# A change to a kernel

A Trainium2 kernel in raw Bass. Each change is traced through the code before it is run; then its result is given, and at the end why.

## The inputs

From the reference program:

~~~python
D_MODEL = 2048
BATCH = 1
SEQ = 128
DEPTH = 1
DEC_BATCH = 1
DEC_SEQ = 256
PAST_LEN = 128
GRID_W = 64
HEAD_DIM = 128
D_MIX = D_MODEL
D_ATTN = D_MIX // 2
D_CONV = D_MIX - D_ATTN
N_HEADS = D_ATTN // HEAD_DIM
N_KV_HEADS = 2
GQA_GROUP = N_HEADS // N_KV_HEADS
D_KV = N_KV_HEADS * HEAD_DIM
CONV_WIDTH = 3
N_EXPERTS = 16
EC_CAPACITY_FACTOR = 2
D_FF_EXPERT = D_MODEL // 2
Q_BLOCK = 128
ROPE_THETA = 10000.0
RMS_EPS = 1e-6
D_IN_PROJ = D_ATTN + 2 * D_KV + 3 * D_CONV
N_MOD = 6
kernel_name = "hybrid_attn_shortconv_ec_moe_dit_step"
_drawn_inputs = setup_inputs
def setup_inputs(seed: int = 0) -> dict:
    key = jax.random.key(seed)
    ks = jax.random.split(key, 24)
    f32 = jnp.float32
    nrm = lambda k, shape, s: jax.random.normal(k, shape, f32) * s
    d_in_s = D_MODEL ** -0.5
    return {
        "x_prompt": nrm(ks[0], (BATCH, SEQ, D_MODEL), 1.0),
        "x_sample": nrm(ks[1], (DEC_BATCH, DEC_SEQ, D_MODEL), 1.0),
        "cache_k": nrm(ks[2], (DEC_BATCH, DEPTH, PAST_LEN, N_KV_HEADS, HEAD_DIM), 1.0),
        "cache_v": nrm(ks[3], (DEC_BATCH, DEPTH, PAST_LEN, N_KV_HEADS, HEAD_DIM), 1.0),
        "c": nrm(ks[4], (DEC_BATCH, D_MODEL), 1.0),
        "c_ctx": nrm(ks[5], (D_MODEL,), 1.0),
        "w_ada": nrm(ks[6], (DEPTH, D_MODEL, N_MOD * D_MODEL), 0.5 * d_in_s),
        "b_ada": nrm(ks[7], (DEPTH, N_MOD * D_MODEL), 0.02),
        "g_norm1": 1.0 + nrm(ks[8], (DEPTH, D_MODEL), 0.02),
        "w_in": nrm(ks[9], (DEPTH, D_MODEL, D_IN_PROJ), d_in_s),
        "g_q": 1.0 + nrm(ks[10], (DEPTH, HEAD_DIM), 0.02),
        "g_k": 1.0 + nrm(ks[11], (DEPTH, HEAD_DIM), 0.02),
        "conv_w": nrm(ks[12], (DEPTH, CONV_WIDTH, D_CONV), CONV_WIDTH ** -0.5),
        "g_attn_out": 1.0 + nrm(ks[13], (DEPTH, D_ATTN), 0.02),
        "g_conv_out": 1.0 + nrm(ks[14], (DEPTH, D_CONV), 0.02),
        "w_out": nrm(ks[15], (DEPTH, D_MIX, D_MODEL), D_MIX ** -0.5),
        "g_norm2": 1.0 + nrm(ks[16], (DEPTH, D_MODEL), 0.02),
        "w_router": nrm(ks[17], (DEPTH, D_MODEL, N_EXPERTS), d_in_s),
        "w_gate": nrm(ks[18], (DEPTH, N_EXPERTS, D_MODEL, D_FF_EXPERT), d_in_s),
        "w_up": nrm(ks[19], (DEPTH, N_EXPERTS, D_MODEL, D_FF_EXPERT), d_in_s),
        "w_down": nrm(ks[20], (DEPTH, N_EXPERTS, D_FF_EXPERT, D_MODEL), D_FF_EXPERT ** -0.5),
    }
def setup_inputs(seed=0):
    import zlib
    import numpy as np
    out = dict(_drawn_inputs(seed))
    spreads = {}
    factors = {'g_norm1': 2.997, 'g_q': 8.0, 'g_attn_out': 8.0, 'g_conv_out': 8.0, 'g_norm2': 8.0}
    for name, (base, spread) in spreads.items():
        noise = np.random.default_rng([zlib.crc32(name.encode()), seed]).standard_normal(out[name].shape)
        drawn = base * np.exp(spread * noise) if base else spread * noise
        out[name] = __import__('jax').numpy.asarray(drawn.astype(out[name].dtype))
    for name, factor in factors.items():
        out[name] = (out[name] * factor).astype(out[name].dtype)
    return out
~~~

## The kernel

This version passes the check below. Parts that the changes do not touch are left out, as marked.

~~~python
from contextlib import ExitStack
import numpy as np
import concourse.bass as bass
from concourse import mybir
F32 = mybir.dt.float32
F32R = mybir.dt.float32r
ALU = mybir.AluOpType
ACT = mybir.ActivationFunctionType
AX_X = mybir.AxisListType.X
P = 128
D = 2048
KC = D // P
T_CTX, T_LAT = 128, 256
T = T_CTX + T_LAT
NT = T // P
HD = 128
# ... lines 17 to 22 left out
D_KV = NKV * HD
N_MOD = 6
NE = 16
FF = D // 2
FC = FF // P
CAP_CTX, CAP_LAT = 2 * T_CTX // NE, 2 * T_LAT // NE
CAP = CAP_CTX + CAP_LAT
PAIRS = NE // 2
ES = 64
# ... lines 32 to 36 left out
SLOT = 4096
BLK = 512
UC = 256
# ... lines 40 to 42 left out
BANK = 512
COLS = [(0, T_CTX), (T_CTX, T)]
EVENTS = 4 * (KC + 1)
EVENTS_FRONT = EVENTS - 4
C_ID, C_ROPE, C_IOTA = 0, P, P + 256
C_OFF = C_IOTA + ES
# ... lines 49 to 51 left out
MATS = [("g", 0), ("u", 0), ("g", 1), ("d", 0), ("u", 1), ("d", 1)]
PER_PAIR = 2 * len(MATS)
RING = 8
# ... lines 55 to 61 stand in the diff
def build(nc, x_prompt, x_sample, cache_k, cache_v, c, c_ctx, w_ada, b_ada, g_norm1, w_in, g_q, g_k, conv_w,
          g_attn_out, g_conv_out, w_out, g_norm2, w_router, w_gate, w_up, w_down, consts,
          y_prompt, y_sample, state_k, state_v):
    with ExitStack() as ctx:
        def sb(name, shape):
            return ctx.enter_context(nc.sbuf_tensor(name, shape, F32))
        def sem(name):
            return ctx.enter_context(nc.semaphore(name))
# ... lines 70 to 72 left out
        ring = sb("ring", [P, RING, SLOT])
# ... lines 74 to 98 left out
        y_rows = x_rows
# ... lines 100 to 102 left out
        at = [0]
# ... lines 104 to 120 left out
        at[0] = cu_at = KC * T - 3 * T
# ... lines 122 to 130 left out
        mod_rows = [late[:, 4 * T:4 * T + BANK], kv_flat[:, 0:BANK]]
        ada_buf = [ring[:, 7, 0:D], ring[:, 7, D:2 * D]]
        sq2, ssum2 = sq, ssum[0]
        ident = sb("ident", [P, P])
        iota_off = sb("iota", [P, ES + 1])
        iota, rank_off = iota_off[:, 0:ES], iota_off[:, ES:ES + 1]
        early = sb("early", [P, 32 * KC + KC * NE + P + 256])
        cond = early[:, 0:32 * KC].rearrange("p (k n) -> p k n", k=KC)
        wr = early[:, 32 * KC:32 * KC + KC * NE].rearrange("p (k e) -> p k e", k=KC)
        ones = early[:, 32 * KC + KC * NE:32 * KC + KC * NE + P]
# ... lines 141 to 146 stand in the diff
        shift_sum = mod_rows[0][:, KC * NE:KC * NE + NT * NE].rearrange("p (t e) -> p t e", t=NT)
        vecT = sb("vecT", [P, V_ALL])
# ... lines 149 to 155 left out
        def moe_piece(n):
            moe_at[0] += n
            assert moe_at[0] <= KC * T
            return hid[:, moe_at[0] - n:moe_at[0]]
        xs = moe_piece(KC * PW).rearrange("p (k s) -> p k s", k=KC)
# ... lines 161 to 167 stand in the diff
        lg_parts = rt[:, 0:T]
        RT = 64
# ... lines 170 to 177 left out
        bank = [psum[:, i, :] for i in range(8)]
# ... lines 179 to 184 left out
        h_hi, h_parts_ready = sem("h_hi"), sem("h_parts_ready")
        normed, mix_hi, mix_pool = sem("normed"), sem("mix_hi"), sem("mix_pool")
# ... lines 187 to 193 stand in the diff
        sq_ready, sq_added, sums_done = sem("sq_ready"), sem("sq_added"), sem("sums_done")
        var_ready, std_ready, inv_ready = sem("var_ready"), sem("std_ready"), sem("inv_ready")
# ... lines 196 to 209 left out
        logits_done, logits_out, logits_turned, shifted, exp2_done, aff_ready = sem("logits_done"), sem("logits_out"), sem("logits_turned"), sem("shifted"), sem("exp2_done"), sem("aff_ready")
        aff_turned, rank_ready, rank_turned, routed = sem("aff_turned"), sem("rank_ready"), sem("rank_turned"), sem("routed")
        rows_turned, rows_out = sem("rows_turned"), sem("rows_out")
        pick_ready, gathered, xs_ready, xs_scaled = sem("pick_ready"), sem("gathered"), sem("xs_ready"), sem("xs_scaled")
        give_ready, give_turned, giveT_ready = sem("give_ready"), sem("give_turned"), sem("giveT_ready")
        sil_ready, act_ready, act_turned, actT_ready = sem("sil_ready"), sem("act_ready"), sem("act_turned"), sem("actT_ready")
        y_out, y_last, sent, added = sem("y_out"), sem("y_last"), sem("sent"), sem("added")
        last_turned, last_out = sem("last_turned"), sem("last_out")
        dve_chain = sem("dve_chain")
        state_out, y_stored = sem("state_out"), sem("y_stored")
# ... lines 220 to 224 left out
        down_rows = w_down.rearrange("a e f d -> (a e f) d")
# ... lines 226 to 228 left out
        U_QKV = 2 * o_b // UC
        U_CONV = 2 * 3 * D_CONV // UC
        U_OUT = 2 * D // UC
# ... lines 232 to 239 stand in the diff
            def link(self, ins):
                self.n += 1
                ins.then_inc(self.s, 1)
                self.eng.wait_ge(self.s, self.n)
        block = ctx.enter_context(nc.Block())
        @block.sync
        def _(sp):
            for n in range(NT):
                src = x_prompt[0] if n == 0 else x_sample[0, (n - 1) * P:n * P, :]
                sp.dma_start(x_rows[:, n, :], src).then_inc(x_in[n], 16)
            sp.wait_ge(small_in, 16 * 11)
            for n in range(4):
                sp.dma_start(ring[:, n, :], ada_rows[n * P:(n + 1) * P, 0:SLOT]).then_inc(w_landed[n], 16)
            with sp.Fori(1, N_ADA1 // 4) as i:
                for n in range(4):
                    sp.wait_ge(w_used, 4 * i + (n - 3))
                    sp.dma_start(ring[:, n, :], ada_rows[bass.ds(i * 4 * P + n * P, P), 0:SLOT]).then_inc(w_landed[n], 16)
            def unit_load(u, src, half, col, more=0):
                if u >= RAW:
                    sp.wait_ge(lo_ready, more + (u - RAW + 1))
                elif u == RAW - 1:
                    sp.wait_ge(w_used, N_ADA1 - 2)
                elif u == 0:
                    sp.wait_ge(w_used, N_ADA1 - 3)
                sp.dma_start(raw_unit(u).rearrange("p (k n) -> p k n", n=UC), src[:, 8 * half:8 * half + 8, bass.ds(col, UC)])\
                    .then_inc(raw_landed[u % RAW], 16)
            def perm_move(m):
                sp.wait_ge(mod_rows_out, m + 1)
# ... lines 268 to 273 left out
            def conv_loads(i):
                for j in range(6):
                    unit_load(U_QKV + j, in_rows, j % 2, i * UC + (o_u, o_c, o_b)[j // 2], 6 * i)
            with sp.Fori(0, 2) as i:
                conv_loads(i)
            perm_move(3)
            with sp.Fori(2, D_CONV // UC) as i:
                conv_loads(i)
# ... lines 282 to 289 stand in the diff
                else:
                    src = (gate_rows if what == "g" else up_rows)[bass.ds(pair * 2 * D + e * D + part * 1024, 1024), :]\
                        .rearrange("(p k) n -> p k n", k=8)
                rows = src.shape[1]
# ... lines 294 to 306 stand in the diff
                    sp.wait_ge(ada_free, 2 + 64)
                if slot == 0:
                    sp.wait_ge(lo_ready, U_ALL)
                if slot == 1:
                    sp.wait_ge(unit_used, U_ALL - 1)
                if slot == 2:
                    sp.wait_ge(unit_used, U_ALL)
                if slot == 3:
                    sp.wait_ge(sums_done, 4)
                expert_load(0, WIDE_AT.index(slot // 2 * 2), slot % 2)
            for j in range(HALF_FIRST):
                sp.wait_ge(half_used, j + 1)
                expert_load(0, j + WIDE, 0)
                sp.wait_ge(moe_used, j + 1)
                expert_load(0, j + WIDE, 1)
            for j in range(HALF_FIRST, PER_PAIR):
                sp.wait_ge(moe_used, j + 1)
                expert_load((j + WIDE) // PER_PAIR, (j + WIDE) % PER_PAIR)
            with sp.Fori(1, PAIRS - 1) as i:
# ... lines 326 to 351 stand in the diff
            nc.gpsimd.memset(cond, 0.0).then_inc(ada_free, 1)
            pool.wait_ge(w_used, N_ADA1 - 2)
# ... lines 354 to 368 left out
        def _(pe):
            def mm(out, lhsT, rhs, start, stop):
                return nc.tensor.matmul(out, lhsT, rhs, start=start, stop=stop, skip_group_check=True)
            pe.wait_ge(small_in, 16 * 11)
            nc.tensor.transpose(bank[1][:, 0:V_ALL], vec_rows, ident[0:V_ALL, 0:V_ALL])
            nc.tensor.transpose(bank[2][:, 0:N_MOD * KC], bias_rows, ident[0:N_MOD * KC, 0:N_MOD * KC]).then_inc(vec_turned, 1)
            def turn_groups(groups, src, banks, done, free):
                for g in groups:
                    free(g)
                    for j in range(4):
                        last = nc.tensor.transpose(banks[g % len(banks)][:, j * P:(j + 1) * P], src(g, j), ident[:, :])
                    last.then_inc(done, 1)
# ... lines 381 to 396 left out
            for k in range(N_ADA1):
# ... lines 398 to 401 left out
                if k == 4:
                    pe.wait_ge(ada_free, 2)
                    pe.wait_ge(sq_added, KC)
                    mm(bank[3][:, 0:T], ones, ssum1, True, True).then_inc(sums_done, 1)
# ... lines 406 to 408 left out
            def event(n):
                m, k = 2 + n // (KC + 1), n % (KC + 1)
                if k < KC:
                    t = KC * (m - 2) + k
                    if k == 0 and m > 2:
                        pe.wait_ge(mod_read, m)
                    pe.wait_ge(ada_landed[t % 2], 16 * (t // 2 + 1))
                    ada(bank[0], k, ada_buf[t % 2], k == 0).then_inc(ada_free, 1)
                else:
                    pe.wait_ge(mod_rows_out, m + 1)
                    turn_mod(bank[0], mod_rows[0])
# ... lines 420 to 423 left out
            for u in range(U_QKV):
                b, half = u // 2, u % 2
# ... lines 426 to 503 left out
            for s in range(U_CONV):
# ... lines 505 to 527 left out
                if s == 21:
                    pe.wait_ge(osq_added, 2 * NH)
                    mm(bank[3][:, 0:T], ones, ssum[0], True, True).then_inc(sums_done, 1)
# ... lines 531 to 537 left out
            for n in range(4):
                b, half = OUT_UNITS[n]
                u = U_QKV + U_CONV + n
                pe.wait_ge(lo_ready, u + 1)
                for j in range(2):
                    if n == 0:
                        pe.wait_ge(conv_out, 23 + j)
                    last = half_chunk(u, j, half, mixed, mix_wait if b == 0 and j == 0 else None, FIRST_BANKS[2 * b + j])
# ... lines 546 to 549 left out
                    if n == 0 and j == 0:
                        pe.wait_ge(csq_added, CCH)
                        mm(bank[4][:, 0:T], ones, ssum[1], True, True).then_inc(sums_done, 1)
# ... lines 553 to 563 left out
            def router(chunks):
                for k in chunks:
                    j = 32 * (k % 4)
                    pe.wait_ge(x1_ready, k + 1)
                    for n, (lo, hi) in enumerate(COLS):
                        last = mm(bank[5 + n][j:j + NE, lo:hi], wr_gain3[n][:, k, :], xT[:, k, lo:hi], k < 4, k >= KC - 4)
                return last
            for b in range(2, U_OUT // 2):
                out_half(b, 0)
                if b == 6:
                    pe.wait_ge(router_ready, 1)
# ... lines 575 to 610 stand in the diff
            last.then_inc(rank_turned, 1)
            def gather_quarter(q):
                for kk in range(4):
                    k = 4 * q + kk
                    for t in range(NT):
                        last = mm(bank[4 + q][:, kk * PW:(kk + 1) * PW], h2_rows[:, t, k * P:(k + 1) * P],
                                  pick[:, t * PW:(t + 1) * PW], t == 0, t == NT - 1)
                last.then_inc(gathered, 1)
            def gather(i):
# ... lines 620 to 627 stand in the diff
                    k = 8 * part + kk
                    for half in range(2):
                        off = kk % 4 * FF + half * BLK
                        last = mm(bank[0 if what == "g" else 1][ES * half:ES * half + ES, :],
                                  xs[:, k, e * ES:(e + 1) * ES], ring[:, slot + sub, off:off + BLK], k == 0, k == KC - 1)
                return last
            def down(slot, e, part):
                for j in range(4):
                    rows = actT[:, j * P + part * ES:j * P + (part + 1) * ES]
                    for c in range(4):
                        row = ES * (c % 2 ^ e)
                        off = j % 2 * D + c * BLK
# ... lines 640 to 652 stand in the diff
                for j in range(4):
                    last = nc.tensor.transpose(bank[4][:, j * P:(j + 1) * P], act[:, j * P:(j + 1) * P], ident[:, :])
                last.then_inc(act_turned, 1)
                pe.wait_ge(giveT_ready, 2 * i + 2)
                pe.wait_ge(actT_ready, 2 * i + (e + 1))
# ... lines 658 to 665 stand in the diff
                        if e == 0 and not first:
                            pe.wait_ge(xs_ready, 4 * i + 4)
                        if not start:
                            pe.wait_ge(sil_ready, 2 * i + e)
# ... lines 670 to 676 stand in the diff
                            pe.wait_ge(added, 16 * i)
# ... lines 678 to 694 stand in the diff
                    else:
                        for sub in range(2):
                            if first and q < 2:
# ... lines 698 to 703 stand in the diff
                            last = up_or_gate(slot, what, e, part, sub)
                            if first and q < HALF_FIRST and sub == 0:
                                last.then_inc(half_used, 1)
                    last.then_inc(moe_used, 1)
                    if q == 3:
                        if not first:
                            pe.wait_ge(y_out, 2 * i)
                        else:
                            pe.wait_ge(mod_read, N_MOD)
                        if not first:
                            for k in range(KC):
                                if k >= 4:
                                    pe.wait_ge(added, 16 * i + (k - 19))
                                send_chunk(k, 4 + k % 4)
                        pe.wait_ge(give_ready, i + 1)
                        for n in range(2):
# ... lines 720 to 737 stand in the diff
            pe.wait_ge(pick_ready, 1)
            round_of(0, first=True)
# ... lines 740 to 746 stand in the diff
            def copy(out, in_):
                return nc.scalar.activation(out, in_, ACT.Copy)
            a.dma_start(ident[:, :], consts[:, C_ID:C_ID + P]).then_inc(small_in, 16)
            a.dma_start(rope, consts[:, C_ROPE:C_ROPE + 256]).then_inc(small_in, 16)
            a.dma_start(iota_off[:, :], consts[:, C_IOTA:C_IOTA + ES + 1]).then_inc(small_in, 16)
            for src, row, n in ((c, V_C, 16), (c_ctx.rearrange("(a d) -> a d", a=1), V_CTX, 16), (g_norm1, V_G1, 16),
                                (g_norm2, V_G2, 16), (g_attn_out, V_GA, AC), (g_conv_out, V_GC, CCH)):
                a.dma_start(vec_rows[row:row + n, :], src[0].rearrange("(k p) -> k p", p=P)).then_inc(small_in, 16)
# ... lines 755 to 777 left out
            def hi_part(u):
# ... lines 779 to 781 left out
                copy(w_part(u, 0), raw_unit(u)).then_inc(hi_ready, 1)
# ... lines 783 to 785 left out
            for k in range(1, KC, 2):
# ... lines 787 to 791 left out
                copy(hp[:, 0, k - 1, :], xhatT[:, k - 1, :]).then_inc(h_hi, 1)
                a.wait_ge(h_act, k // 2 + 1)
                copy(hp[:, 0, k, :], xhatT[:, k, :]).then_inc(h_hi, 1)
# ... lines 795 to 805 left out
            for u in range(U_QKV):
# ... lines 807 to 810 left out
                if u % 2:
                    b = u // 2
                    for t in range(NT):
# ... lines 814 to 817 left out
                        dst = kv_rows[:, t, (b - 4) * UC:(b - 3) * UC] if b >= 4 else q_rows[:, t, b * UC:(b + 1) * UC]
# ... lines 819 to 824 left out
            for s in range(U_CONV + 1):
# ... lines 826 to 873 left out
                if s == 22:
                    root(ssum[0])
                    a.wait_ge(state_out, 32)
                    for k in range(AC):
                        a.wait_ge(normed, k + 1)
                        copy(ap[:, 0, k, :], mixT[:, k, :]).then_inc(mix_hi, 1)
# ... lines 880 to 882 left out
            for k in range(CCH):
# ... lines 884 to 887 left out
                copy(cp[:, 0, k, :], mixT[:, AC + k, :]).then_inc(mix_hi, 1)
                if k == 1:
                    hi_part(U_QKV + U_CONV + 2)
            def sq2_chunk(c):
# ... lines 892 to 894 left out
                nc.scalar.activation(sq2[c % 2], xT[:, c, :], ACT.Square).then_inc(sq2_ready, 1)
# ... lines 896 to 900 left out
            a.wait_ge(logits_done, 1)
            copy(lg_parts[:, 0:T_CTX], bank[5][:, 0:T_CTX]).then_inc(logits_out, 1)
            root(rstd2)
            rows_banks = [bank[7], bank[1], bank[2], bank[5]]
            def rows_copy_out(groups):
                for g in groups:
                    a.wait_ge(rows_turned, g + 1)
                    part, half = g // NT // 2, g // NT % 2
                    nc.scalar.activation(h2_rows[:, g % NT, part * 1024:(part + 1) * 1024].rearrange("p (a b) -> p a b", a=8)[:, :, 64 * half:64 * half + 64],
                                         rows_banks[g % 4][:, :].rearrange("p (b a) -> p a b", a=8), ACT.Copy,
# ... lines 911 to 915 left out
            rows_copy_out(range(1, 12))
            def silu(i, e, first):
                a.wait_ge(moe_used, PER_PAIR * i + (2 + 4 * e))
                if not (first and e == 0):
# ... lines 920 to 927 stand in the diff
                last.then_inc(y_out, 1)
            def round_of(i, first=False, last_pair=False):
                silu(i, 0, first)
                for e in range(2):
# ... lines 932 to 957 stand in the diff
            tt, ts, stt = nc.vector.tensor_tensor, nc.vector.tensor_scalar, nc.vector.scalar_tensor_tensor
            copy = nc.vector.tensor_copy
            v.wait_ge(vec_turned, 1)
            copy(vecT[:, :], bank[1][:, 0:V_ALL])
            copy(biasT[:, :], bank[2][:, 0:N_MOD * KC]).then_inc(vec_ready, 1)
# ... lines 963 to 967 left out
            for k in range(KC):
                v.wait_ge(sq_ready, k + 1)
                if k == 0:
                    copy(ssum1, sq1[0]).then_inc(sq_added, 1)
                else:
                    v.wait_ge(sq_added, k)
                    tt(ssum1, ssum1, sq1[k % 2], ALU.add).then_inc(sq_added, 1)
            roots = [0]
            def invert_root(out, sums, n, done=None):
                roots[0] += 1
                ts(out, sums, 1.0 / n, EPS, ALU.mult, ALU.add).then_inc(var_ready, 1)
# ... lines 979 to 984 left out
            v.wait_ge(sums_done, 1)
# ... lines 986 to 993 left out
            def mod_out(m):
                v.wait_ge(mod_turned, m + 1)
                src = bank[(2, 3, 0, 0, 0, 2)[m]][:, :].rearrange("p (c j n) -> p j c n", c=4, j=4)
# ... lines 997 to 1001 left out
            def gains(which, scale_m, row):
                stt(gain[:, which, :, :], mod3[:, scale_m * KC:(scale_m + 1) * KC, :], 1.0,
                    vecT[:, row:row + KC].unsqueeze(2).to_broadcast([P, KC, 2]), ALU.add, ALU.mult).then_inc(gains_ready, 1)
                v.wait_ge(gains_ready, which + 1)
            v.wait_ge(w_used, N_ADA1)
            for m in range(2):
                copy(mod_rows[m], bank[m][:, :]).then_inc(mod_rows_out, 1)
# ... lines 1009 to 1025 left out
            def prep(b):
                src, g0 = (q_rows[:, :, b * UC:(b + 1) * UC], 0) if b < 4 else (kv_rows[:, :, 0:D_KV], HD)
                rows = src.rearrange("p t (h d) -> p t h d", d=HD)
# ... lines 1029 to 1032 left out
                squares = tmp[:, 0:NT * UC].rearrange("p (t h d) -> p t h d", t=NT, d=HD)
                sums = stat[:, 0:2 * NT]
# ... lines 1035 to 1082 left out
            def conv_chunk(b, j):
                src = bank[1 + j][:, 0:T]
# ... lines 1085 to 1169 left out
            def x1_chunk(c):
# ... lines 1171 to 1174 left out
                src = bank[FIRST_BANKS[c] if c < 4 else 1 + c % 2]
# ... lines 1176 to 1184 left out
            def router():
                gains(1, 4, V_G2)
                v.wait_ge(wr_in, 16)
                v.wait_ge(perm_moved, 16 * 16)
                v.wait_ge(vecs_in, 32)
                for m in range(2):
                    last = tt(perm_raw[:, m, :, :], perm_raw[:, m, :, :], perm_vec[:, m, :].unsqueeze(1).to_broadcast([P, 2, KC]), ALU.add)
                ch.link(last)
                stt(perm_raw[:, 1, :, :], perm_raw[:, 1, :, :], 1.0, perm_vec[:, 2, :].unsqueeze(1).to_broadcast([P, 2, KC]),
                    ALU.add, ALU.mult).then_inc(perm_ready, 1)
                for n in range(2):
                    tt(wr_gain3[n], wr, gain[:, 1, :, n:n + 1].to_broadcast([P, KC, NE]), ALU.mult)
                for n in range(2):
                    ch.link(tt(shift_prod.rearrange("p (k e) -> p k e", k=KC), wr,
                               mod3[:, 3 * KC:4 * KC, n:n + 1].to_broadcast([P, KC, NE]), ALU.mult))
                    ch.link(nc.vector.tensor_reduce(shift_sum[:, n, :], shift_prod.rearrange("p (k e) -> p e k", k=KC), AX_X, ALU.add))
                copy(shift_sum[:, 2, :], shift_sum[:, 1, :]).then_inc(router_ready, 1)
# ... lines 1202 to 1248 left out
            stt(rank, rank, rank_off[0:RT], mask, ALU.add, ALU.mult).then_inc(rank_ready, 1)
            v.wait_ge(rank_turned, 1)
            from_tiles(slotP, bank[4][:, P:P + 2 * RT].rearrange("p (h e) -> p h e", h=2)).then_inc(routed, 1)
            def make(i):
                six = [P, 6, ES]
                pick3 = pick.rearrange("p (a s) -> p a s", a=6)
                tt(pick3, slotP[:, bass.ds(6 * i, 6)].unsqueeze(2).to_broadcast(six),
                   iota.unsqueeze(1).to_broadcast(six), ALU.is_equal).then_inc(pick_ready, 1)
                v.wait_ge(pick_ready, i + 1)
                aff = affP[:, bass.ds(6 * i, 6)].rearrange("p (t e) -> p t e", e=2)
                by_tile = pick.rearrange("p (t e s) -> p t e s", t=NT, e=2)
                tt(give[:, :, 0:2 * ES].rearrange("p t (e s) -> p t e s", e=2), by_tile,
                   aff.unsqueeze(3).to_broadcast([P, NT, 2, ES]), ALU.mult)
                last = tt(give[:, :, 2 * ES:], by_tile[:, :, 0, :], aff[:, :, 0:1].to_broadcast([P, NT, ES]), ALU.mult)
                last.then_inc(give_ready, 1)
            def xs_out(i, quarters):
                v.wait_ge(perm_ready, 1)
                for q in quarters:
                    v.wait_ge(gathered, 4 * i + (q + 1))
                    src = bank[4 + q][:, :].rearrange("p (k e s) -> p k e s", k=4, e=2)
                    dst = xs[:, 4 * q:4 * q + 4, :].rearrange("p k (e s) -> p k e s", e=2)
                    for n, (lo, hi) in enumerate(((0, CAP_CTX), (CAP_CTX, ES))):
                        scale = perm_raw[:, 1, n, 4 * q:4 * q + 4].unsqueeze(2).unsqueeze(3).to_broadcast([P, 4, 2, hi - lo])
                        tt(dst[:, :, :, lo:hi], src[:, :, :, lo:hi], scale, ALU.mult).then_inc(xs_scaled, 1)
                    for n, (lo, hi) in enumerate(((0, CAP_CTX), (CAP_CTX, ES))):
                        shift = perm_raw[:, 0, n, 4 * q:4 * q + 4].unsqueeze(2).unsqueeze(3).to_broadcast([P, 4, 2, hi - lo])
                        v.wait_ge(xs_scaled, 8 * i + (2 * q + n + 1))
                        last = tt(dst[:, :, :, lo:hi], dst[:, :, :, lo:hi], shift, ALU.add)
                    last.then_inc(xs_ready, 1)
            def add(k, b):
                for n, (lo, hi) in enumerate(COLS):
                    last = stt(xT[:, k, lo:hi], bank[b][:, lo:hi], mod3[:, 5 * KC + k, n:n + 1], xT[:, k, lo:hi],
                               ALU.mult, ALU.add)
                last.then_inc(added, 1)
# ... lines 1283 to 1289 stand in the diff
                        if not first:
                            for k in range(KC):
                                v.wait_ge(sent, 16 * i + (k - 15))
                                add(k, 4 + k % 4)
                        if not last_pair:
                            v.wait_ge(give_turned, 2 * i + 2)
                            make(i + 1)
# ... lines 1297 to 1320 stand in the diff
    half = HD // 2
    inv = (np.float32(10000.0) ** (-np.arange(0, half, 2, dtype=np.float32) / np.float32(half))).astype(np.float32)
# ... lines 1323 to 1325 left out
    for n in range(T_LAT // P):
        rows = ang[n * P:(n + 1) * P]
# ... lines 1328 to 1350 left out
~~~

## The check

Each version is built for the chip and then run in the instruction-level simulator with its race detector on. The run must end, and the outputs must be finite and agree with the reference within bounds. A version can fail by a data race, a semaphore race, a deadlock, NaN or inf, wrong values, a read of memory that it has not written, or a refusal by the build. The simulator fills memory that was never written with NaN and refuses most reads of bytes that still belong to an earlier tile.

## Change 1, to the kernel above

~~~diff
--- before.py
+++ after.py
@@ -55,7 +55,10 @@
 WIDE = RING // 2
 LAST = PER_PAIR * (PAIRS - 1)
 FIRST_BANKS = [1, 2, 5, 6]
-LAST_BANKS = [2, 3, 0, 1]
+LAST_MATS = [("g", 0), ("u", 0), ("g", 1), ("u", 1)]
+TAIL = [(0, 512), (512, 512), (1024, 512), (1536, 256), (1792, 256)]
+TAIL_LOADS = [(0, 1024), (1024, 512), (1536, 256), (1792, 256)]
+TAIL_BANKS = [2, 3, 0, 1, 2]
 WIDE_AT = [4, 0, 2, 6]
 FIRST_LOADS = [4, 5, 6, 0, 1, 2, 3, 7]
 HALF_FIRST = WIDE
@@ -141,6 +144,7 @@
         rope = early[:, 32 * KC + KC * NE + P:]
         give = early[:, 0:9 * ES].rearrange("p (t s) -> p t s", t=NT)
         pick = early[:, 9 * ES:15 * ES]
+        actT1 = early[:, 9 * ES:9 * ES + BANK]
         wr_gain = [rope, ssum[1][:, 0:KC * NE]]
         wr_gain3 = [w.rearrange("p (k e) -> p k e", k=KC) for w in wr_gain]
         shift_prod = mod_rows[0][:, 0:KC * NE]
@@ -161,7 +165,8 @@
         act = moe_piece(BANK)
         actT = moe_piece(BANK)
         rt_at = moe_at[0]
-        y_sb = [moe_piece(2 * BANK), moe_piece(2 * BANK)]
+        y_all = moe_piece(4 * BANK)
+        y_sb = [y_all[:, 0:2 * BANK], y_all[:, 2 * BANK:]]
         giveT = [moe_piece(T), moe_piece(T)]
         slotP, affP = moe_piece(6 * PAIRS), moe_piece(6 * PAIRS)
         rt = hid[:, rt_at:rt_at + 4 * BANK]
@@ -187,7 +192,7 @@
         ada_landed = [sem("ada_landed0"), sem("ada_landed1")]
         ada_free = sem("ada_free")
         moe_landed = [sem(f"moe_landed{n}") for n in range(WIDE)]
-        last_landed = [sem(f"last_landed{n}") for n in range(4)]
+        tail_landed = [sem(f"tail_landed{n}") for n in range(len(TAIL_LOADS))]
         moe_used, half_used = sem("moe_used"), sem("half_used")
         vec_turned, vec_ready, cond_ready = sem("vec_turned"), sem("vec_ready"), sem("cond_ready")
         x_turned, x_out_dve, x_out_act = sem("x_turned"), sem("x_out_dve"), sem("x_out_act")
@@ -232,8 +237,15 @@
         U_ALL = U_QKV + U_CONV + U_OUT
         OUT_UNITS = [(0, 0), (1, 0), (0, 1), (1, 1)] + [(b, half) for b in range(2, U_OUT // 2) for half in range(2)]
         DRAINED = [[], [], [0], [1, 2], [3]] + [[s - 1] for s in range(5, U_OUT + 1)]
-        def chunks_of(q):
-            return range(4 * q, 4 * q + 4)
+        def chunks_of(b):
+            first, width = TAIL[b]
+            return range(first // P, (first + width) // P)
+        def tail_slot(load, e):
+            first, width = TAIL_LOADS[load]
+            slot = WIDE_AT[e] if load == 0 else WIDE_AT[min(load + 1, WIDE - 1)]
+            flat = ring[:, slot:slot + 2, :].rearrange("p s n -> p (s n)")
+            at = (0, e * SLOT, e * SLOT // 2, SLOT + e * SLOT // 2)[load]
+            return flat[:, at:at + FC * width].rearrange("p (f n) -> p f n", f=FC)
         class Chain:
             def __init__(self, eng, s):
                 self.eng, self.s, self.n = eng, s, 0
@@ -282,8 +294,8 @@
             perm_move(4)
             for j, (b, half) in enumerate(OUT_UNITS):
                 unit_load(U_QKV + U_CONV + j, out_rows, half, b * UC)
-            def expert_load(pair, q, sub=None):
-                what, e = MATS[q // 2]
+            def expert_load(pair, q, sub=None, mats=MATS):
+                what, e = mats[q // 2]
                 part, slot = q % 2, WIDE_AT[q % WIDE]
                 if what == "d":
                     src = down_rows[bass.ds(pair * 2 * FF + e * FF + part * BLK, BLK), :].rearrange("(p j) n -> p j n", j=4)
@@ -294,13 +306,13 @@
                 dst = ring[:, slot:slot + 2, :].rearrange("p s n -> p (s n)").rearrange("p (k n) -> p k n", k=rows)
                 lo, hi = (0, rows) if sub is None else (sub * rows // 2, (sub + 1) * rows // 2)
                 sp.dma_start(dst[:, lo:hi, :], src[:, lo:hi, :]).then_inc(moe_landed[q % WIDE], 16)
-            def last_down_load(q, sub):
-                e, part, slot = MATS[q // 2][1], q % 2 * 2 + sub, WIDE_AT[q % WIDE] + sub
+            def tail_load(load, e):
+                col, width = TAIL_LOADS[load]
+                dst = tail_slot(load, e)
                 for half in range(2):
                     first = (PAIRS - 1) * 2 * FF + e * FF + half * BLK
-                    src = down_rows[first:first + BLK, part * BLK:(part + 1) * BLK].rearrange("(p j) n -> p j n", j=4)
-                    dst = ring[:, slot, half * 4 * BLK:(half + 1) * 4 * BLK].rearrange("p (j n) -> p j n", j=4)
-                    sp.dma_start(dst, src).then_inc(last_landed[part], 16)
+                    src = down_rows[first:first + BLK, col:col + width].rearrange("(p j) n -> p j n", j=4)
+                    sp.dma_start(dst[:, 4 * half:4 * half + 4, :], src).then_inc(tail_landed[load], 16)
             sp.wait_ge(unit_used, U_QKV + U_CONV)
             for slot in FIRST_LOADS:
                 if slot == 7:
@@ -326,26 +338,18 @@
                 for j in range(PER_PAIR):
                     sp.wait_ge(moe_used, PER_PAIR * i + (j + 1))
                     expert_load(i + (j + WIDE) // PER_PAIR, (j + WIDE) % PER_PAIR)
-            for j, used in ((0, 1), (1, 2)):
+            for j in range(WIDE):
+                sp.wait_ge(moe_used, LAST + j + 1)
+                expert_load(PAIRS - 1, j + WIDE, mats=LAST_MATS)
+            for load, e, used in ((0, 0, 5), (0, 1, 6), (1, 0, 7), (1, 1, 7), (2, 0, 8), (2, 1, 8), (3, 0, 8), (3, 1, 8)):
                 sp.wait_ge(moe_used, LAST + used)
-                expert_load(PAIRS - 1, j + WIDE)
-            for j, used in ((2, 3), (3, 4)):
-                sp.wait_ge(moe_used, LAST + used)
-                for sub in range(2):
-                    last_down_load(j + WIDE, sub)
-            for j, used in ((4, 5), (5, 6)):
-                sp.wait_ge(moe_used, LAST + used)
-                expert_load(PAIRS - 1, j + WIDE)
-            for j, used in ((6, 7), (7, 9)):
-                for sub in range(2):
-                    sp.wait_ge(moe_used, LAST + used + sub)
-                    last_down_load(j + WIDE, sub)
-            for q in range(4):
-                cols = slice(q * BLK, (q + 1) * BLK)
-                sp.wait_ge(last_out, NT * (q + 1))
+                tail_load(load, e)
+            for b, (col, width) in enumerate(TAIL):
+                cols = slice(col, col + width)
+                sp.wait_ge(last_out, NT * (b + 1))
                 sp.dma_start(y_prompt[0, :, cols], y_rows[:, 0, cols]).then_inc(y_stored, 16)
                 sp.dma_start(y_sample[0, :, cols].rearrange("(n p) d -> p n d", p=P), y_rows[:, 1:NT, cols]).then_inc(y_stored, 16)
-            sp.wait_ge(y_stored, 16 * 8)
+            sp.wait_ge(y_stored, 16 * 2 * len(TAIL))
         @block.gpsimd
         def _(pool):
             nc.gpsimd.memset(ones, 1.0).then_inc(ada_free, 1)
@@ -575,36 +579,37 @@
                     mm(bank[4][:, 0:NT * NE], ones, shift_sum.rearrange("p t e -> p (t e)"), True, True)
                     router(range(0, 10))
                 if b == 7:
-                    router(range(10, 13))
+                    router(range(10, 14))
                 out_half(b, 1)
             event(EVENTS_FRONT)
-            router(range(13, KC)).then_inc(logits_done, 1)
+            router(range(14, KC)).then_inc(logits_done, 1)
+            def sums(squares, n):
+                for t in range(NT):
+                    last = mm(bank[4][:, 64 + t:65 + t], squares[:, t * P:(t + 1) * P], ones[:, 0:1], n == 0 and t == 0, n == 2)
+                return last
             pe.wait_ge(sq2_added, KC - 2)
+            sums(ssum2, 0)
+            pe.wait_ge(logits_out, 2)
+            for t in range(NT):
+                last = nc.tensor.transpose(bank[3][:, t * P:(t + 1) * P], lg_parts[:, t * P:(t + 1) * P], ident[:, :])
+            last.then_inc(logits_turned, 1)
             pe.wait_ge(sq2_ready, KC)
-            for t in range(NT):
-                for n, squares in enumerate((ssum2, sq2[0], sq2[1])):
-                    last = mm(bank[4][:, 64 + t:65 + t], squares[:, t * P:(t + 1) * P], ones[:, 0:1], n == 0, n == 2)
-            last.then_inc(sums_done, 1)
+            sums(sq2[0], 1)
+            sums(sq2[1], 2).then_inc(sums_done, 1)
             rows_banks = [bank[7], bank[1], bank[2], bank[5]]
             def rows_free(g):
                 if g >= 4:
                     pe.wait_ge(rows_out, g - 3)
             def rows_src(g, j):
                 return xT[:, g // NT * 4 + j, g % NT * P:(g % NT + 1) * P]
-            turn_groups(range(3), rows_src, rows_banks, rows_turned, rows_free)
-            pe.wait_ge(logits_out, 2)
-            for t in range(NT):
-                last = nc.tensor.transpose(bank[3][:, t * P:(t + 1) * P], lg_parts[:, t * P:(t + 1) * P], ident[:, :])
-            last.then_inc(logits_turned, 1)
-            turn_groups(range(3, 5), rows_src, rows_banks, rows_turned, rows_free)
-            event(EVENTS_FRONT + 1)
+            turn_groups(range(4), rows_src, rows_banks, rows_turned, rows_free)
             pe.wait_ge(aff_ready, 1)
             for h in range(2):
                 last = nc.tensor.transpose(bank[3][0:RT, h * P:(h + 1) * P], aff2[:, h, :], ident[:, :])
             last.then_inc(aff_turned, 1)
-            turn_groups(range(5, 9), rows_src, rows_banks, rows_turned, rows_free)
-            event(EVENTS_FRONT + 2)
-            turn_groups(range(9, 12), rows_src, rows_banks, rows_turned, rows_free)
+            turn_groups(range(4, 8), rows_src, rows_banks, rows_turned, rows_free)
+            event(EVENTS_FRONT + 1)
+            turn_groups(range(8, 12), rows_src, rows_banks, rows_turned, rows_free)
             pe.wait_ge(rank_ready, 1)
             for h in range(2):
                 last = nc.tensor.transpose(bank[4][:, P + h * RT:P + (h + 1) * RT], rank[:, h * P:(h + 1) * P], ident[0:RT, 0:RT])
@@ -620,8 +625,8 @@
                 pe.wait_ge(pick_ready, i + 1)
                 for q in range(4):
                     gather_quarter(q)
-            def send_chunk(k, b, by_block=False):
-                n, o = (k // 2 % 2, k // 4 * UC + k % 2 * P) if by_block else (k // 4 % 2, k // 8 * BLK + k % 4 * P)
+            def send_chunk(k, b):
+                n, o = k // 4 % 2, k // 8 * BLK + k % 4 * P
                 mm(bank[b][:, 0:T], y_sb[n][:, o:o + P], giveT[n], True, True).then_inc(sent, 1)
             def up_or_gate(slot, what, e, part, sub):
                 for kk in range(4 * sub, 4 * sub + 4):
@@ -640,13 +645,15 @@
                         last = mm(bank[2 + c // 2][row:row + ES, :], rows, ring[:, slot + j // 2, off:off + BLK],
                                   part == 0 and j == 0, part == 1 and j == 3)
                 return last
-            def down_block(slot, e, part, out):
+            def down_tail(b, out):
+                first, width = TAIL[b]
+                load = max(n for n, (at, _) in enumerate(TAIL_LOADS) if at <= first)
+                at = first - TAIL_LOADS[load][0]
                 for f in range(FC):
-                    rows = actT[:, (f % 4) * P + (f // 4) * ES:(f % 4) * P + (f // 4 + 1) * ES]
-                    for half in range(2):
-                        off = (2 * f + half) * UC
-                        row = ES * (half ^ e)
-                        last = mm(out[row:row + ES, :], rows, ring[:, slot, off:off + UC], f == 0, f == FC - 1)
+                    for e, rows in enumerate((actT, actT1)):
+                        o = (f % 4) * P + (f // 4) * ES
+                        last = mm(out[ES * e:ES * e + ES, 0:width], rows[:, o:o + ES], tail_slot(load, e)[:, f, at:at + width],
+                                  f == 0, f == FC - 1)
                 return last
             def turn_act(i, e):
                 pe.wait_ge(act_ready, 2 * i + (e + 1))
@@ -658,8 +665,9 @@
             def landed(i, q, first):
                 pe.wait_ge(moe_landed[q % WIDE], 48 * i + (32 if first and q < WIDE else 16 * (q // WIDE + 3)))
             def round_of(i, first=False, last_pair=False):
-                for q in range(PER_PAIR):
-                    what, e = MATS[q // 2]
+                mats = LAST_MATS if last_pair else MATS
+                for q in range(2 * len(mats)):
+                    what, e = mats[q // 2]
                     part, slot = q % 2, WIDE_AT[q % WIDE]
                     start = first and e == 0
                     if part == 0 and what == "g":
@@ -670,7 +678,7 @@
                     if part == 0 and what == "u" and not start:
                         pe.wait_ge(act_ready, 2 * i + e)
                     if part == 0 and what == "d":
-                        if e == 1 and not last_pair:
+                        if e == 1:
                             gather(i + 1)
                             pe.wait_ge(xs_ready, 4 * i + 5)
                         if not first:
@@ -678,17 +686,6 @@
                         if not start:
                             pe.wait_ge(y_out, 2 * i + e)
                         turn_act(i, e)
-                    if last_pair and what == "d":
-                        for sub in range(2):
-                            block = 2 * part + sub
-                            pe.wait_ge(last_landed[block], 32 * (e + 1))
-                            out = bank[LAST_BANKS[block]][:, 0:UC] if e else bank[2 + block // 2][:, block % 2 * UC:(block % 2 + 1) * UC]
-                            down_block(slot + sub, e, block, out).then_inc(moe_used, 1)
-                            if e == 1:
-                                if block:
-                                    turn_result(block - 1)
-                                send_last(block)
-                        continue
                     landed(i, q, first)
                     if what == "d":
                         last = down(slot, e, part)
@@ -698,6 +695,8 @@
                                 for quarter in ([0, 1], [2], [3], [])[2 * q + sub]:
                                     gather_quarter(quarter)
                                 if q == 0 and sub == 0:
+                                    event(EVENTS_FRONT + 2)
+                                if q == 0 and sub == 1:
                                     pe.wait_ge(mod_rows_out, N_MOD)
                                     turn_mod(bank[2], act)
                                 pe.wait_ge(xs_ready, 2 * q + sub + 1)
@@ -720,18 +719,24 @@
                             for t in range(NT):
                                 last = nc.tensor.transpose(bank[2 + n][:, t * P:(t + 1) * P], give[:, t, n * ES:n * ES + P], ident[:, :])
                             last.then_inc(give_turned, 1)
-            def send_last(q):
-                pe.wait_ge(y_last, q + 1)
-                if q == 0:
-                    pe.wait_ge(y_out, 2 * PAIRS - 1)
-                for k, b in zip(chunks_of(q), [4, 5, 6, 7] if q == 0 else [7, 4, 5, 6]):
-                    if q and b < 7:
-                        pe.wait_ge(last_out, NT * (q - 1) + b - 3)
-                    send_chunk(k, b, by_block=True)
-            def turn_result(q):
-                pe.wait_ge(added, 16 * (PAIRS - 1) + 4 * (q + 1))
+                    if last_pair and q == 5:
+                        pe.wait_ge(added, 16 * i)
+                        turn_act(i, 0)
+                    if last_pair and q == 7:
+                        turn_act(i, 1)
+            def send_last(b):
+                pe.wait_ge(y_last, b + 1)
+                for n, k in enumerate(chunks_of(b)):
+                    to = (4, 5, 6, 7)[n] if b == 0 else (7, 4, 5, 6)[n]
+                    if b and to < 7:
+                        pe.wait_ge(last_out, NT * (b - 1) + to - 3)
+                    mm(bank[to][:, 0:T], y_all[:, k * P:(k + 1) * P], giveT[0], True, True).then_inc(sent, 1)
+            def turn_result(b):
+                pe.wait_ge(added, 16 * (PAIRS - 1) + chunks_of(b)[-1] + 1)
                 for t in range(NT):
-                    for j, k in enumerate(chunks_of(q)):
+                    if b:
+                        pe.wait_ge(last_out, NT * (b - 1) + t + 1)
+                    for j, k in enumerate(chunks_of(b)):
                         last = nc.tensor.transpose(bank[4 + t][:, j * P:(j + 1) * P], xT[:, k, t * P:(t + 1) * P], ident[:, :])
                     last.then_inc(last_turned, 1)
             pe.wait_ge(rows_out, 12)
@@ -740,7 +745,13 @@
             with pe.Fori(1, PAIRS - 1) as i:
                 round_of(i)
             round_of(PAIRS - 1, last_pair=True)
-            turn_result(3)
+            for b in range(len(TAIL)):
+                pe.wait_ge(tail_landed[max(b - 1, 0)], 64)
+                down_tail(b, bank[TAIL_BANKS[b]]).then_inc(moe_used, 1)
+                if b:
+                    turn_result(b - 1)
+                send_last(b)
+            turn_result(len(TAIL) - 1)
         @block.scalar
         def _(act_e):
             a = act_e
@@ -920,8 +931,8 @@
                     a.wait_ge(act_turned, 2 * i + e)
                 nc.scalar.activation(act.rearrange("p (a b) -> p a b", a=4), bank[0][:, :].rearrange("p (b a) -> p a b", a=4),
                                      ACT.Silu).then_inc(sil_ready, 1)
-            def rows_copy(i, e, last_pair=False):
-                a.wait_ge(moe_used, PER_PAIR * i + (10 if last_pair else 8 + 4 * e))
+            def rows_copy(i, e):
+                a.wait_ge(moe_used, PER_PAIR * i + (8 + 4 * e))
                 for half in range(2):
                     row = ES * (half ^ e)
                     last = copy(y_sb[half][row:row + ES, :].rearrange("p (b n) -> p b n", b=2), psum[row:row + ES, 2:4, :])
@@ -932,26 +943,24 @@
                     a.wait_ge(give_turned, 2 * i + (e + 1))
                     copy(giveT[e], bank[2 + e][:, 0:T]).then_inc(giveT_ready, 1)
                 silu(i, 1, first)
-                rows_copy(i, 0, last_pair)
                 if not last_pair:
+                    rows_copy(i, 0)
                     rows_copy(i, 1)
-            def result_out(q):
+            def result_out(b):
+                first, width = TAIL[b]
                 for t in range(NT):
-                    a.wait_ge(last_turned, NT * q + t + 1)
-                    copy(y_rows[:, t, q * BLK:(q + 1) * BLK], bank[4 + t][:, :]).then_inc(last_out, 1)
+                    a.wait_ge(last_turned, NT * b + t + 1)
+                    copy(y_rows[:, t, first:first + width], bank[4 + t][:, 0:width]).then_inc(last_out, 1)
             round_of(0, first=True)
             with a.Fori(1, PAIRS - 1) as i:
                 round_of(i)
             round_of(PAIRS - 1, last_pair=True)
-            for q in range(4):
-                a.wait_ge(moe_used, LAST + 13 + q)
-                for half in range(2):
-                    row = ES * (half ^ 1)
-                    last = copy(y_sb[half][row:row + ES, q * UC:(q + 1) * UC], bank[LAST_BANKS[q]][row:row + ES, 0:UC])
-                last.then_inc(y_last, 1)
-                if q:
-                    result_out(q - 1)
-            result_out(3)
+            for b, (first, width) in enumerate(TAIL):
+                a.wait_ge(moe_used, LAST + 2 * len(LAST_MATS) + b + 1)
+                copy(y_all[:, first:first + width], bank[TAIL_BANKS[b]][:, 0:width]).then_inc(y_last, 1)
+                if b:
+                    result_out(b - 1)
+            result_out(len(TAIL) - 1)
         @block.vector
         def _(v):
             ch = Chain(v, dve_chain)
@@ -1283,7 +1292,7 @@
             def round_of(i, first=False, last_pair=False):
                 for e in range(2):
                     v.wait_ge(sil_ready, 2 * i + (e + 1))
-                    v.wait_ge(moe_used, PER_PAIR * i + (4 if e == 0 else 12 if last_pair else 10))
+                    v.wait_ge(moe_used, PER_PAIR * i + (4 if e == 0 else 8 if last_pair else 10))
                     by_row = act.rearrange("p (a b) -> p a b", a=4)
                     tt(by_row, bank[1][:, :].rearrange("p (b a) -> p a b", a=4), by_row, ALU.mult).then_inc(act_ready, 1)
                     if e == 0:
@@ -1297,24 +1306,25 @@
                     elif not last_pair:
                         xs_out(i + 1, range(3))
                     v.wait_ge(act_turned, 2 * i + (e + 1))
-                    copy(actT, bank[4][:, :]).then_inc(actT_ready, 1)
+                    copy(actT1 if last_pair and e else actT, bank[4][:, :]).then_inc(actT_ready, 1)
                     if e and not last_pair:
                         xs_out(i + 1, range(3, 4))
             v.wait_ge(routed, 1)
             v.wait_ge(rows_out, 12)
+            make(0)
+            xs_out(0, range(2))
             v.wait_ge(ada_free, 2 + 64)
-            make(0)
             copy(act, bank[0][:, :]).then_inc(mod_rows_out, 1)
-            xs_out(0, range(4))
+            xs_out(0, range(2, 4))
             mod_out(N_MOD - 1)
             round_of(0, first=True)
             with v.Fori(1, PAIRS - 1) as i:
                 round_of(i)
             round_of(PAIRS - 1, last_pair=True)
-            for q in range(4):
-                for n, (k, b) in enumerate(zip(chunks_of(q), [4, 5, 6, 7] if q == 0 else [7, 4, 5, 6])):
-                    v.wait_ge(sent, 16 * (PAIRS - 1) + 4 * q + n + 1)
-                    add(k, b)
+            for b in range(len(TAIL)):
+                for n, k in enumerate(chunks_of(b)):
+                    v.wait_ge(sent, 16 * (PAIRS - 1) + k + 1)
+                    add(k, (4, 5, 6, 7)[n] if b == 0 else (7, 4, 5, 6)[n])
 def constants():
     out = np.zeros((P, C_ALL), np.float32)
     out[:, C_ID:C_ID + P] = np.eye(P, dtype=np.float32)
~~~

### Trace

1. The hunks, in the diff's order.
 - Constants: `LAST_BANKS` gives way to `LAST_MATS`, `TAIL` (5 column blocks), `TAIL_LOADS` (4) and `TAIL_BANKS = [2, 3, 0, 1, 2]`.
 - SBUF: `actT1` aliases `early` columns 576..1088, and `y_all` joins the two `y_sb` pieces.
 - Semaphores: `tail_landed` replaces `last_landed`.
 - `chunks_of`, `tail_slot`: block and ring arithmetic.
 - SP queue: `tail_load`, the last pair's loads, five store rounds.
 - PE front: router split 14/2, `sums` on bank 4, logits turned earlier, `event(EVENTS_FRONT + 1)` moved later.
 - PE helpers: `send_chunk` loses `by_block`, and `down_tail` replaces `down_block`.
 - PE round: last pair runs g0, u0, g1, u1; `event(EVENTS_FRONT + 2)` moves into round 0, and `turn_mod` moves from sub 0 to sub 1 there.
 - PE tail: `send_last`, `turn_result`, the five-block loop.
 - ScalarE: last-pair row copies removed, tail copies by block.
 - VectorE: `actT1`, the threshold 8, the copy of bank 0 into `act` moved after `xs_out(0, range(2))`, tail adds.

2. Are the ring slots free for the last pair's loads? `LAST` = 84. q=0..3 are g0 and u0 in both lists, so the loads from pair 6 still fit. q=4..7 wait for `moe_used` 85..88 and reuse slot pairs 4, 0, 2, 6. Load 0 goes to slots 4-5 (e=0, used 5, q=4 finished) and slots 0-1 (e=1, used 6). Load 1 goes to slots 2-3 at used 7, at offsets 0 and 4096, length 8*512 = 4096. Loads 2 and 3 go to slots 6-7 at used 8, at offsets 0, 2048, 4096, 6144, length 2048 each. They are disjoint and fill 8192. Each `tail_landed` receives 2 experts * 2 halves * 16 = 64, and `pe.wait_ge(tail_landed[max(b - 1, 0)], 64)` waits for the whole count, on load 0, 0, 1, 2, 3. This closes.

3. Do weights and rows match in `down_tail`? f = 4*half + j holds row 4p + j of that half; the left operand starts at `(f % 4) * P + (f // 4) * ES`, which equals `j * P + part * ES` in `down`. Output rows are 0..63 for e=0 and 64..127 for e=1. `giveT[0]` is made from `give` columns 0..127, expert 0 then expert 1. The layouts agree. Different quadrants of one bank keep separate has_written state (the Trainium skill, "PSUM — Partial Sum Buffer"), so the two interleaved groups do not clear each other.

4. Does `actT1` overwrite something live? It covers `pick`, part of `ones` and part of `rope`. It is written after `act_turned` 16, on the PE queue behind the gathers of pair 7 and the old `ones` matmuls. VectorE's own `pick` reads are long finished, since `give_ready` preceded the turns. The size fits: 1088 <= 1152. The printed uses close; other uses of `rope` are partly left out.

5. Tail banks and counts. Bank 2 at b=0 follows `giveT_ready` 16 in `turn_act`; banks 0 and 1 follow `act_ready` 16 there; bank 2 again at b=4 follows `y_last` 1 in `send_last(0)`. `turn_act(i, 0)` at q=5 waits `added` 112, so bank 4 is free; `actT_ready` guards its second use. `silu(7, 1)` needs `moe_used` 90 and `act_turned` 15, both from PE by q=5. For b=1, `turn_result(0)` waits `added` 116, then sends use banks 7, 4, 5, 6 with `last_out` 1..3. For b=4, bank 4 waits `last_out` 10; final `turn_result(4)` waits `added` 128. ScalarE gives `y_last` b+1 before `result_out(b-1)`, so no cycle appears. Stores wait 3, 6, 9, 12, 15, and 160 in all.

6. Front of PE. `router(range(10, 14))` at b=7 needs `x1_ready` 14, which belongs to the chunks of b=6. `sums` uses start only at n=0, t=0; columns 65 and 66 then find clear bits and overwrite, then accumulate. Group 3 of the row turns uses bank 5, whose logits were copied out before `logits_out` 2. No fault shows here.

7. The moved event. `EVENTS_FRONT` = 64, so event 66 has m = 2 + 66//17 = 5 and k = 66 - 51 = 15. It executes `ada(bank[0], k, ada_buf[t % 2], k == 0).then_inc(ada_free, 1)` with t = 63, into bank 0. Can slot 7 then deadlock? SP waits `ada_free` 66 before its last first-load, which is q=3 sub 1. PE runs event 66 already at q=0, after landing only slots 4 and 5. No deadlock.

8. Who reads bank 0, and who next writes it? The reader is VectorE: `copy(act, bank[0][:, :]).then_inc(mod_rows_out, 1)`. It now stands after `make(0)`, `xs_out(0, range(2))` and `v.wait_ge(ada_free, 2 + 64)`.

 The next writer is PE in round 0. At q=0, sub=0 the order is: gather quarters 0 and 1; `event(EVENTS_FRONT + 2)`; `pe.wait_ge(xs_ready, 1)`; `up_or_gate(slot, "g", 0, 0, 0)`. That call writes `bank[0 if what == "g" else 1]`, starting at k=0, on partitions 0..63 and 64..127 and all 512 columns: the whole bank.

9. Does any wait order that write after the copy? The wait on `mod_rows_out` is now inside `if q == 0 and sub == 1:`, after the sub 0 gate matmuls. `start` is true for first and e=0, so neither `sil_ready` nor `act_ready` is waited for. `landed` concerns only weights. `xs_ready` 1 comes from quarter 0 of `xs_out`, which VectorE finishes before quarter 1 and before the bank 0 copy. The earlier form placed the `mod_rows_out` wait at sub 0, ahead of the first gate write.

 So once `xs_ready` is 1, PE may start k=0 of the gate in bank 0 while VectorE still has quarter 1 to scale and shift. VectorE later reads bank 0 with only `ada_free` 66 behind it. That increment orders the event before the copy, but says nothing about the gate. Nothing orders the copy and the gate writes.

10. Could the accesses be harmlessly disjoint? The copy reads all of `bank[0][:, :]`, and both gate halves cover the bank. The Trainium skill's PSUM page says a TensorE write and a VectorE read of one bank and quadrant at once is a collision, and that hardware does not arbitrate. Beyond the collision, the start at k=0 replaces the last modulation row block, so values would also be wrong: gate sums would enter `act`, then `turn_mod(bank[2], act)` and `mod3`. That is a consequence, met later.

11. Does the sub 1 wait itself hang? `xs_out(0, range(2))` needs `gathered` 2, already issued at sub 0; `ada_free` 66 is issued there too. VectorE reaches `mod_rows_out` and PE passes. The run continues rather than blocking.

12. Weighing. Tail, ring, aliases and counts close on printed lines. The certain fault is in round 0: gate writes to bank 0 with no order against VectorE's copy of the modulation rows. It occurs before the last-pair code, and the race detector should report it ahead of any comparison of outputs. The forecast is a data race on PSUM bank 0.

Verdict before the run: it fails with a data race (chance of passing: 4 in 100).

### Result

The version failed with a data race.

~~~text
RaceCondition: Single-core race (core 0)
READ(early) without proper synchronization with prior op WRITE(early) which is DVE instruction #530, but this READ is only synchronized with DVE instructions through #529.
Prior Instruction I-7342 : DVE TensorTensor wait:S[pick_ready]>=1 out=[dt.float32@early_set:[[1152, 128], [192, 3], [1, 128]]] in=[dt.float32@early_set+576:[[1152, 128], [1, 384]], dt.float32@hid_set+5936:[[6144, 128], [1, 6], [0, 64]]] op=AluOpType.mult 
Current Instruction I-4544 :  PE Matmult wait:S[ada_landed1]>=512 out=[dt.float32@psum_set:[[4096, 32], [1, 512]]] in=[dt.float32@ring_set+30720:[[32768, 128], [1, 512]], dt.float32@early_set+480:[[1152, 128], [1, 32]]] start_tensor_calc=False stop_tensor_calc=True tile_size=(128, 32) tile_position=(0, 0) 
~~~

## Trying a fix

The PE Matmult that waits for `ada_landed1` at 512 is event 66: t = 63, k = 15. It reads `cond` at `early` 480..511. The prior TensorTensor is VectorE's write of `give` in `make(0)`, `early` 0..575. Change 1 put `event(EVENTS_FRONT + 2)` behind `pick_ready` and `make(0)` ahead of `v.wait_ge(ada_free, 2 + 64)`, so `give` may replace `cond` first. This repair orders the `give` write after event 66. The gathers ahead of that event need only `pick`, so the wait belongs between the two products, for pair 0; before `make(0)` it would deadlock. For the separate bank 0 fault of step 9 it also waits for `mod_rows_out` before the sub 0 gate; only the transposes of `turn_mod` stay at sub 1.

~~~diff
--- before.py
+++ after.py
@@ -697,6 +697,6 @@
                                 if q == 0 and sub == 0:
                                     event(EVENTS_FRONT + 2)
+                                    pe.wait_ge(mod_rows_out, N_MOD)
                                 if q == 0 and sub == 1:
-                                    pe.wait_ge(mod_rows_out, N_MOD)
                                     turn_mod(bank[2], act)
                                 pe.wait_ge(xs_ready, 2 * q + sub + 1)
@@ -1259,5 +1259,5 @@
             v.wait_ge(rank_turned, 1)
             from_tiles(slotP, bank[4][:, P:P + 2 * RT].rearrange("p (h e) -> p h e", h=2)).then_inc(routed, 1)
-            def make(i):
+            def make(i, first=False):
                 six = [P, 6, ES]
                 pick3 = pick.rearrange("p (a s) -> p a s", a=6)
@@ -1265,4 +1265,6 @@
                    iota.unsqueeze(1).to_broadcast(six), ALU.is_equal).then_inc(pick_ready, 1)
                 v.wait_ge(pick_ready, i + 1)
+                if first:
+                    v.wait_ge(ada_free, 2 + 64)
                 aff = affP[:, bass.ds(6 * i, 6)].rearrange("p (t e) -> p t e", e=2)
                 by_tile = pick.rearrange("p (t e s) -> p t e s", t=NT, e=2)
@@ -1312,7 +1314,6 @@
             v.wait_ge(routed, 1)
             v.wait_ge(rows_out, 12)
-            make(0)
+            make(0, first=True)
             xs_out(0, range(2))
-            v.wait_ge(ada_free, 2 + 64)
             copy(act, bank[0][:, :]).then_inc(mod_rows_out, 1)
             xs_out(0, range(2, 4))
~~~

Event 66 needs only `pick_ready` and landed data, so it runs and raises `ada_free` to 66. VectorE then writes `give`, scales quarters 0 and 1, whose gathers are already issued, and copies bank 0. PE starts the gate only after that copy, so both hazards close without a cycle. The copy still follows the moved wait. The remaining risk is a fault in the large tail rewrite or in left-out lines that this early race hid. Chance of passing: 85 in 100.

The patched version passed the check.

The pass confirms the two waits together, not each alone; the patched version was not run on a chip. It cures the overlap, but first gate matmuls no longer overlap VectorE's copy, and `xs_out(0, range(2))` now follows event 66; `give` could be written after it. "between the two products" is wrong: `pick` is a comparison (`ALU.is_equal`), and the wait stands ahead of both products of `give`. That `turn_mod` transposes is a left-out line.

## Why change 1 failed

Deciding rule: a write must be ordered after another engine's earlier read of the same bytes. The Trainium skill's page "Trainium Architecture — The Big Picture" says that engines run in parallel and synchronize only through semaphores. In the kernel before the change, VectorE waited for `ada_free` 66 ahead of `make(0)`, and the event had raised it. A chip could multiply the last modulation chunk by `give` values.

The trace in hindsight. The forecast of a data race came true, but for another pair of accesses: steps 8 to 10 and 12 blame bank 0, while the message names `early`.

Step 7 computed k = 15 and t = 63 but followed only bank 0 and ring slot 7, not the operand `cond`.

Step 4, "part of `ones`": `actT1` covers 576..1087, so all of `ones` (768..895), plus `wr` from 576.

Step 12, "Tail, ring, aliases and counts close": the order of `give` and `cond`, which share columns, did not. "data race on PSUM bank 0" was not the pair reported.

The bank 0 race does follow from the printed code, but no run shows it. The patched version closes it by waiting for `mod_rows_out` before the first gate. Step 11, which finds no hang, is not contradicted: the first run ended on a race. Step 6 rested partly on left-out logits lines.

To carry over. When an instruction is moved later, or another engine's wait for its completion is moved behind a write, list all its operands as well as its output, and check which aliased names may now be written before it has read them. Here `cond` shared columns with `give`.
